# A change to a kernel

A Trainium2 kernel in Tile for eight cores. Each change is traced through the code before it is run; then its result is given, and at the end why.

## The inputs

From the reference program:

~~~python
D_MODEL = 1024
BATCH = 1
SEQ = 512
DEPTH = 2
D_BRANCH = 512
D_MIX = 3 * D_BRANCH
A_HEADS = 4
A_QK_DIM = 64
A_V_DIM = 2 * A_QK_DIM
A_QK_COLS = A_HEADS * 2 * A_QK_DIM
A_V_COLS = A_HEADS * A_V_DIM
B_HEADS = 4
B_QK_DIM = 64
B_V_DIM = 128
B_QK_COLS = B_HEADS * B_QK_DIM
B_V_COLS = B_HEADS * B_V_DIM
RET_CHUNK = 128
ROPE_BASE = 10000.0
C_GROUPS = 4
C_GROUP_DIM = D_BRANCH // C_GROUPS
POOL_WINDOWS = (2, 4, 8, 16)
NUM_BUCKETS = 32
MAX_DISTANCE = 128
Q_BLOCK = 128
EPS = 1e-6
COLUMN_SIZES = (A_QK_COLS, A_QK_COLS, A_V_COLS, D_BRANCH,
                B_QK_COLS, B_QK_COLS, B_V_COLS, D_BRANCH,
                D_BRANCH, D_BRANCH)
D_IN = 2 * A_QK_COLS + A_V_COLS + 2 * B_QK_COLS + B_V_COLS + 4 * D_BRANCH
kernel_name = "hybrid_diffattn_retention_pool_encoder"
_drawn_inputs = setup_float32
def setup_float32(seed: int = 0) -> dict:
    key = jax.random.key(0)
    ks = jax.random.split(key, 11)
    x = jax.random.normal(ks[0], (BATCH, SEQ, D_MODEL), jnp.float32)
    norm_w = 1.0 + 0.05 * jax.random.normal(ks[1], (DEPTH, D_MODEL), jnp.float32)
    w_in = jax.random.normal(ks[2], (DEPTH, D_MODEL, D_IN), jnp.float32) * D_MODEL ** -0.5
    diff_lambda = 0.1 * jax.random.normal(ks[3], (DEPTH, 4, A_QK_DIM), jnp.float32)
    diff_subln_w = 1.0 + 0.05 * jax.random.normal(ks[4], (DEPTH, A_V_DIM), jnp.float32)
    e = jnp.stack([5.0 + jnp.arange(B_HEADS, dtype=jnp.float32),
                   5.5 + jnp.arange(B_HEADS, dtype=jnp.float32)])
    ret_decay_logit = (jnp.log(jnp.power(2.0, e) - 1.0)[None]
                       + 0.05 * jax.random.normal(ks[5], (DEPTH, 2, B_HEADS), jnp.float32))
    pool_w = jax.random.normal(ks[6], (DEPTH, C_GROUPS, C_GROUP_DIM, C_GROUP_DIM), jnp.float32) * C_GROUP_DIM ** -0.5
    pool_scale = 0.5 + 0.1 * jax.random.normal(ks[7], (DEPTH, D_BRANCH), jnp.float32)
    w_out = jax.random.normal(ks[8], (DEPTH, D_MIX, D_MODEL), jnp.float32) * D_MIX ** -0.5
    rel_bias = 0.1 * jax.random.normal(ks[9], (NUM_BUCKETS, A_HEADS), jnp.float32)
    final_norm_w = 1.0 + 0.05 * jax.random.normal(ks[10], (D_MODEL,), jnp.float32)
    return {'x': x, 'norm_w': norm_w, 'w_in': w_in, 'diff_lambda': diff_lambda,
            'diff_subln_w': diff_subln_w, 'ret_decay_logit': ret_decay_logit,
            'pool_w': pool_w, 'pool_scale': pool_scale, 'w_out': w_out,
            'rel_bias': rel_bias, 'final_norm_w': final_norm_w}
def setup_float32(seed=0):
    import zlib
    import numpy as np
    out = dict(_drawn_inputs(seed))
    spreads = {}
    factors = {'diff_lambda': 4.214, 'diff_subln_w': 3.336}
    for name, (base, spread) in spreads.items():
        noise = np.random.default_rng([zlib.crc32(name.encode()), seed]).standard_normal(out[name].shape)
        drawn = base * np.exp(spread * noise) if base else spread * noise
        out[name] = __import__('jax').numpy.asarray(drawn.astype(out[name].dtype))
    for name, factor in factors.items():
        out[name] = (out[name] * factor).astype(out[name].dtype)
    return out
def setup_inputs():
    return {k: jnp.asarray(v).astype(jnp.bfloat16) for k, v in setup_float32(0).items()}
~~~

## The kernel

This version passes the check below.

~~~python
import math
import ml_dtypes
import numpy as np
from concourse import bass, mybir
from concourse.libnrt import (
    PhysicalAddress,
    get_dma_mask_from_physical,
    logical_to_physical_core_id,
)
from concourse.kernels.custom_comms.operand import DstId, remote_transfer
A = mybir.ActivationFunctionType
OP = mybir.AluOpType
AX = mybir.AxisListType
BF = mybir.dt.bfloat16
F32 = mybir.dt.float32
I16 = mybir.dt.int16
EPS = 1e-6
OFF = dict(aq=0, ak=512, av=1024, ag=1536, bq=2048, bk=2304, bv=2560, bg=3072, cu=3584, cg=4096)
def input_shard_spec():
    heads = ("core_b", "hbm")
    return {
        "x": (None, "core_a", None),
        "rel_bias": (None, heads),
        "pool_w": (None, heads, None, None),
        "pool_scale": (None, heads),
        "ret_decay_logit": (None, None, heads),
    }
def _bucket(d):
    half, exact = 16, 8
    n = np.abs(d)
    nf = np.maximum(n, 1).astype(np.float32)
    large = exact + (np.log(nf / np.float32(exact)) / np.float32(math.log(128 / exact))
                     * np.float32(half - exact)).astype(np.int32)
    large = np.minimum(large, half - 1)
    return np.where(d > 0, half, 0) + np.where(n < exact, n, large)
def _constants():
    bf = ml_dtypes.bfloat16
    eye = np.eye(128, dtype=np.float32)
    pair = (np.arange(128)[:, None] % 64 == np.arange(128)[None, :] % 64) * 0.125
    cc = np.concatenate([eye, eye[::-1], pair], 1)
    cb = np.zeros((8, 128, 320), np.float32)
    for c in range(8):
        j, h = c % 4, c // 4
        w = (2, 4, 8, 16)[j]
        s = np.arange(256) + 256 * h
        lo = np.clip(s - w // 2, 0, 512)
        hi = np.clip(s + (w - w // 2), 0, 512)
        inv = 1.0 / (hi - lo)
        at = 0
        for b, first, n in ((0, 0, 144), (1, 112, 144), (2, 240, 16), (3, 0, 16)):
            base = 256 * h + 128 * b if b < 2 else 256 * (1 - h) + 128 * (b - 2)
            sp = np.arange(128)[:, None] + base
            cb[c, :, at:at + n] = (((sp >= lo) & (sp < hi)) * inv - (sp == s))[:, first:first + n]
            at += n
    cf = np.zeros((2, 128, 259), np.float32)
    theta = 1.0 / (10000.0 ** np.linspace(0.0, 1.0, 32))
    for h in range(2):
        ang = theta[:, None] * (np.arange(256) + 256 * h)[None, :]
        cos, sin = np.cos(ang), np.sin(ang)
        cf[h, :, 0:256] = np.concatenate([cos, cos, -sin, sin], 0)
        cf[h, :, 256:259] = (2 * h - 1, h, 1 - h)
    oh = np.zeros((2, 32, 2, 512), np.float32)
    n = np.arange(512) - 255
    for h in range(2):
        for i, dd in enumerate((n, n + 256 * (1 - 2 * h))):
            oh[h, _bucket(dd), i, np.arange(512)] = 1.0
    return cc.astype(bf), cb.astype(bf), cf, oh.reshape(2, 32, 1024).astype(bf)
def _masks(ps, pds):
    n = len(pds)
    per = min(16 // n, 8)
    taken, out = 0, [0] * n
    order = sorted(range(n), key=lambda i: bin(get_dma_mask_from_physical(ps, pds[i])).count("1"))
    for i in order:
        free = get_dma_mask_from_physical(ps, pds[i]) & ~taken
        mine = [e for e in range(16) if free >> e & 1][:per]
        assert len(mine) == per
        out[i] = sum(1 << e for e in mine)
        taken |= out[i]
    return out
def _exchange(tc, cc, sem, sends, done):
    for arm in tc.SwitchCoreId([mybir.EngineType.Pool], n=512):
        r = arm.logical % 8
        todo = sends(r)
        pds = [logical_to_physical_core_id(arm.logical - r + d, arm.node_id_4, trn_type="TRN2") for d, _, _ in todo]
        transfers = []
        for pd, mask, (_, src, dst) in zip(pds, _masks(arm.pa.phys, pds), todo):
            pa = PhysicalAddress.from_phys(pd)
            transfers.append(remote_transfer(dst_ids=[DstId(rid=pa.rid, pnc=pa.pnc)], dma_engine_mask=mask,
                                             remote_sem=sem.sem, src=src, dst=dst))
        cc.remote_dma_fused(transfers, local_sem=done)
def kernel(tc, ins, outs):
    with tc.manual_schedule():
        _kernel(tc, ins, outs)
def _kernel(tc, ins, outs):
    nc = tc.nc
    cc_np, cb_np, cf_np, oh_np = _constants()
    cc_d = nc.inline_tensor(cc_np, name="cc_d")
    cb_d = nc.inline_tensor(cb_np, name="cb_d")
    cf_d = nc.inline_tensor(cf_np, name="cf_d")
    oh_d = nc.inline_tensor(oh_np, name="oh_d")
    scr = nc.dram_tensor("bias_scr", [1, 1024], BF)
    with (tc.sbuf_pool(name="sbuf", bufs=1) as pool, tc.sbuf_pool(name="work", bufs=2) as work,
          tc.psum_pool(name="ps", bufs=4) as pp, tc.psum_pool(name="ps2", bufs=2) as pp2):
        def T(shape, dt, name):
            return pool.tile(shape, dt, name=name)
        def bank(name, dt=F32):
            n = 512 if dt == F32 else 1024
            return pp.tile([128, n], dt, name=name, tag="bank")
        def pair_bank(name):
            return pp2.tile([128, 2, 512], F32, name=name, tag="pair")
        pid = nc.sync.partition_id()
        j = nc.sync.snap(pid % 4)
        h = nc.sync.snap(pid // 4)
        PK = [[T([128, 256], BF, f"pk{l}{i}") for i in range(2)] for l in range(2)]
        PV = [[T([128, 384], BF, f"pv{l}{b}") for b in range(2)] for l in range(2)]
        MX0 = [T([128, 4, 256], BF, f"mx0{i}") for i in range(3)]
        MX1 = [T([128, 4, 64], BF, f"mx1{i}") for i in range(3)]
        XR1 = T([128, 8, 64], BF, "xr1t")
        XT1 = [T([128, 4, 256], BF, f"xt1{i}") for i in range(2)]
        ST = T([4, 256], F32, "st")
        OB = T([128, 8, 512], BF, "OB")
        shared = [t[:] for t in (*PK[0], *PK[1], *PV[0], *PV[1], *MX0, *MX1, *XT1, XR1, ST, OB)]
        xr = [T([128, 1024], BF, f"xr{b}") for b in range(2)]
        CC = T([128, 384], BF, "CC")
        PR = T([40, 128], BF, "PR")
        rb = T([32, 1], BF, "rb")
        oh_s = T([32, 1024], BF, "oh_s")
        warm = T([128, 512], BF, "warm")
        nc.vector.memset(warm[:], 0.0)
        nc.vector.memset(PR[:], 0.0)
        nc.scalar.dma_start(out=xr[0][:], in_=ins["x"][0, 0:128])
        nc.scalar.dma_start(out=xr[1][:], in_=ins["x"][0, 128:256])
        nc.scalar.dma_start(out=CC[:], in_=cc_d[:, :])
        nc.scalar.dma_start(out=PR[0:16], in_=ins["norm_w"].rearrange("l (k p) -> (l k) p", p=128))
        nc.scalar.preload_act_table_set("natural_log_exp_and_others")
        dd = T([128, 384], F32, "dd")
        nc.gpsimd.iota(dd[:], [[1, 384]], base=-128, channel_multiplier=-1, allow_small_or_imprecise_dtypes=True)
        nc.gpsimd.dma_start(out=rb[:], in_=ins["rel_bias"][:, :])
        jp = nc.gpsimd.snap(nc.gpsimd.partition_id() % 4)
        dl = T([128, 2, 2], BF, "dl")
        nc.gpsimd.dma_start(out=dl[:].rearrange("p l a -> p (l a)"),
                            in_=ins["ret_decay_logit"].rearrange("l a o -> (o l a)").unsqueeze(0).broadcast_to([128, 4]))
        nc.gpsimd.dma_start(out=PR[16:18], in_=ins["diff_subln_w"][:, :])
        nc.gpsimd.dma_start(out=PR[18:20], in_=ins["pool_scale"][:, :])
        nc.gpsimd.dma_start(out=PR[20:22], in_=ins["norm_w"][1, bass.ds(jp * 256, 256)].rearrange("(k p) -> k p", p=128))
        nc.gpsimd.dma_start(out=PR[22:30, 0:64], in_=ins["diff_lambda"].rearrange("l a d -> (l a) d"))
        nc.gpsimd.dma_start(out=PR[32:40], in_=ins["final_norm_w"].rearrange("(k p) -> k p", p=128))
        W = [{n: T([128, 8, w], BF, f"W{n}{l}") for n, w in
              (("ak", 128), ("bkq", 128), ("aq", 128), ("vu", 384), ("ag", 128), ("bg", 128), ("cg", 128))}
             for l in range(2)]
        def wload(l, name, tile=None, dst=0, width=128, ks=slice(0, 8)):
            src = ins["w_in"][l, :, bass.ds(j * width + OFF[name], width)].rearrange("(k p) f -> p k f", p=128)
            return nc.sync.dma_start(out=W[l][tile or name][:, ks, dst:dst + width], in_=src[:, ks])
        nc.sync.dma_start(out=oh_s[:], in_=oh_d[bass.ds(h, 1)].rearrange("o p f -> p (o f)"))
        wload(0, "ak")
        wload(0, "bk", "bkq", 0, 64)
        wload(0, "bq", "bkq", 64, 64)
        CF = T([128, 259], F32, "CF")
        nc.sync.dma_start(out=CF[:], in_=cf_d[bass.ds(h, 1)].rearrange("o p f -> p (o f)"))
        wload(0, "aq")
        ident = CC[:, 0:128]
        flip = CC[:, 128:256]
        dup = CC[:, 256:384]
        tab = CF[:, 0:256]
        ones = T([128, 128], BF, "ones")
        nc.vector.memset(ones[:], 1.0)
        onesf = T([128, 128], F32, "onesf")
        nc.vector.memset(onesf[:], 1.0)
        eps = T([128, 1], F32, "eps")
        nc.vector.memset(eps[:], EPS)
        nc.vector.memset(OB[0:64], 0.0)
        def keep_warm(n, dst=None):
            dst = bank("wps")[:] if dst is None else dst
            for _ in range(n):
                nc.tensor.matmul(dst, warm[:, 0:128], warm[:, 0:dst.shape[1]], start=True, stop=True)
        DKQ = T([128, 2, 128], BF, "DKQ")
        pick = ident.rearrange("p (a d) -> p a d", a=2)
        nc.gpsimd.tensor_copy(DKQ[:, :, 0:64], pick)
        nc.gpsimd.tensor_copy(DKQ[:, :, 64:96], pick[:, :, 32:64])
        nc.gpsimd.tensor_copy(DKQ[:, :, 96:128], pick[:, :, 0:32])
        keep_warm(7)
        gs = T([1, 1024], BF, "gs")
        gp = pair_bank("gp")
        for i in range(2):
            nc.tensor.matmul(gp[0:1, i], rb[:], oh_s[:, 512 * i:512 * i + 512], start=True, stop=True)
        da, db = T([128, 384], F32, "da"), T([128, 384], F32, "db")
        ssq = T([128, 2], F32, "ssq")
        rc0 = T([128, 2], F32, "rc0")
        xj = T([128, 1024], BF, "xj")
        xj2 = T([128, 1024], BF, "xj2")
        nc.scalar.activation(xj[:], xr[0][:], A.Square, accum_out=ssq[:, 0:1])
        nc.vector.scalar_tensor_tensor(xj2[:], xr[1][:], 1.0, xr[1][:], op0=OP.mult, op1=OP.mult, accum_out=ssq[:, 1:2])
        for b in range(2):
            nc.scalar.activation(rc0[:, b:b + 1], ssq[:, b:b + 1], A.Ln, bias=eps[:], scale=1.0 / 1024)
            nc.scalar.activation(rc0[:, b:b + 1], rc0[:, b:b + 1], A.Exp, scale=-0.5)
            nc.vector.tensor_scalar(xr[b][:], xr[b][:], rc0[:, b:b + 1], 0.0, op0=OP.mult, op1=OP.add)
        nwp = bank("nwp", BF)
        nc.tensor.transpose(nwp[:, 0:16], PR[0:16, :], ident[0:16, 0:16])
        nwf = T([128, 16], F32, "nwf")
        nc.vector.tensor_copy(nwf[:], nwp[:, 0:16])
        nc.vector.tensor_copy(gs[:, 0:512], gp[0:1, 0])
        nc.scalar.copy(gs[:, 512:1024], gp[0:1, 1])
        nc.sync.dma_start(out=scr[:, :], in_=gs[:])
        wload(0, "av", "vu", 0)
        wload(0, "bv", "vu", 128, ks=slice(0, 4))
        TB = T([128, 2, 384], BF, "TB")
        nc.sync.dma_start(out=TB[:], in_=bass.AP(tensor=scr, offset=0, ap=[[1, 128], [512, 2], [1, 384]]))
        wload(0, "bv", "vu", 128, ks=slice(4, 8))
        wload(0, "cu", "vu", 256)
        XT0 = T([128, 8, 256], BF, "xt0")
        tps = [bank("tp", BF), bank("tp", BF)]
        def transpose_x(b):
            for k in range(8):
                nc.tensor.transpose(tps[k // 4][:, 256 * (k % 4) + 128 * b:256 * (k % 4) + 128 * b + 128],
                                    xr[b][:, 128 * k:128 * k + 128], ident)
        transpose_x(0)
        transpose_x(1)
        keep_warm(2)
        for k in range(8):
            src = tps[k // 4][:, 256 * (k % 4):256 * (k % 4) + 256]
            if k < 4:
                nc.vector.tensor_scalar(XT0[:, k], src, nwf[:, k:k + 1], 0.0, op0=OP.mult, op1=OP.add)
            else:
                nc.scalar.activation(XT0[:, k], src, A.Copy, scale=nwf[:, k:k + 1])
        nc.vector.tensor_scalar(da[:], dd[:], 0.0, 0.0, op0=OP.max, op1=OP.add)
        nc.vector.tensor_scalar(db[:], dd[:], -1.0, 0.0, op0=OP.mult, op1=OP.max)
        BANDS = ((0, 0, 0, 144, 0), (0, 1, 112, 144, 144), (1, 0, 240, 16, 288), (1, 1, 0, 16, 304))
        bulk = []
        def in_turn(dma, after=None):
            if len(bulk) >= 4:
                after = bulk[-4]
            if after is not None:
                tc.add_manual_dep(dma.ins, after.ins.name,
                                  mybir.DependencyInfo(mybir.DependencyClass.Sync, mybir.DependencyReason.DATA), reason="load order")
            bulk.append(dma)
        def gate_loads(l, after=None):
            for name in (("cu",) if l else ()) + ("bg", "cg", "ag"):
                to = W[l]["vu"][:, :, 256:384] if name == "cu" else W[l][name][:]
                src = ins["w_in"][l, :, bass.ds(j * 128 + OFF[name], 128)].rearrange("(k p) f -> p k f", p=128)
                for k in (0, 4):
                    in_turn(nc.sync.dma_start(out=to[:, k:k + 4], in_=src[:, k:k + 4]), after)
                    after = None
        gate_loads(0)
        CB = T([128, 320], BF, "CB")
        in_turn(nc.sync.dma_start(out=CB[:], in_=cb_d[bass.ds(pid, 1)].rearrange("o p f -> p (o f)")))
        pw = T([128, 2, 128], BF, "pw")
        in_turn(nc.sync.dma_start(out=pw[:], in_=ins["pool_w"].rearrange("l o c d -> c (l o) d")))
        xc = T([128, 2, 256], BF, "xc")
        in_turn(nc.sync.dma_start(out=xc[:], in_=ins["x"][0, :, bass.ds(j * 256, 256)].rearrange("(b p) d -> p b d", p=128)))
        WO0 = T([128, 12, 256], BF, "WO0")
        for i in (2, 0, 1):
            in_turn(nc.sync.dma_start(out=WO0[:, 4 * i:4 * i + 4],
                                      in_=ins["w_out"][0, 512 * i:512 * i + 512, bass.ds(j * 256, 256)].rearrange("(k p) f -> p k f", p=128)))
        def second_loads(names, after=None):
            for name, tile, dst, width in names:
                src = ins["w_in"][1, :, bass.ds(j * width + OFF[name], width)].rearrange("(k p) f -> p k f", p=128)
                for k in range(0, 8, 4 if width == 128 else 8):
                    e = k + (4 if width == 128 else 8)
                    in_turn(nc.sync.dma_start(out=W[1][tile][:, k:e, dst:dst + width], in_=src[:, k:e]), after)
                    after = None
        second_loads((("ak", "ak", 0, 128), ("bk", "bkq", 0, 64), ("bq", "bkq", 64, 64), ("aq", "aq", 0, 128)))
        DT = [T([128, 2, 384], F32, f"DT{l}") for l in range(2)]
        PT = T([128, 40], F32, "PT")
        nlam = T([128, 2], F32, "nlam")
        swl = T([128, 2], F32, "swl")
        lg = T([128, 2, 2], F32, "lg")
        lamp = T([64, 2, 2], F32, "lamp")
        lgo = T([128, 2, 2], F32, "lgo")
        def small_parameters():
            pr = bank("pr", BF)
            nc.tensor.transpose(pr[:, 0:40], PR[:, :], ident[0:40, 0:40])
            nc.vector.tensor_copy(PT[:], pr[:, 0:40])
            lv = PT[0:64, 22:30].rearrange("p (l a) -> p l a", l=2)
            nc.vector.tensor_mul(lamp[:], lv[:, :, 0::2], lv[:, :, 1::2])
        def lambdas():
            lps = bank("lps")
            nc.tensor.matmul(lps[:, 0:4], onesf[0:64, :], lamp[:].rearrange("p l a -> p (l a)"), start=True, stop=True)
            lame = T([128, 2, 2], F32, "lame")
            nc.scalar.activation(lame[:].rearrange("p l a -> p (l a)"), lps[:, 0:4], A.Exp)
            nc.gpsimd.tensor_sub(nlam[:], lame[:, :, 1], lame[:, :, 0])
            for l in range(2):
                li = 0.8 - 0.6 * math.exp(-0.3 * l)
                nc.gpsimd.tensor_scalar(nlam[:, l:l + 1], nlam[:, l:l + 1], -li, 0.0, op0=OP.add, op1=OP.add)
                nc.gpsimd.tensor_scalar(swl[:, l:l + 1], PT[:, 16 + l:17 + l], 1.0 - li, 0.0, op0=OP.mult, op1=OP.add)
        def decay_start(l):
            return nc.gpsimd.tensor_scalar(DT[l][:, 0], db[:], lg[:, l, 1:2], 0.0, op0=OP.mult, op1=OP.add)
        def decay_tables(l):
            nc.vector.scalar_tensor_tensor(DT[l][:, 0], da[:], lg[:, l, 0:1], DT[l][:, 0], op0=OP.mult, op1=OP.add)
            nc.scalar.activation(DT[l][:, 0], DT[l][:, 0], A.Exp)
            nc.scalar.activation(DT[l][:, 1], dd[:], A.Exp, scale=lgo[:, l, 0:1], bias=lgo[:, l, 1:2])
        lgn = T([128, 2, 2], F32, "lgn")
        nc.vector.scalar_tensor_tensor(lgn[:], dl[:], -1.0, dl[:], op0=OP.mult, op1=OP.min)
        nc.scalar.activation(lgn[:], lgn[:], A.Exp)
        nc.scalar.activation(lgn[:], lgn[:], A.Ln, bias=1.0)
        def decay_parameters():
            nc.gpsimd.tensor_scalar(lg[:], dl[:], 0.0, 0.0, op0=OP.min, op1=OP.add)
            nc.gpsimd.tensor_sub(lg[:], lg[:], lgn[:])
            lsel = T([128, 2, 2], F32, "lsel")
            nc.gpsimd.tensor_mul(lsel[:], lg[:], CF[:, 257:259].unsqueeze(1).broadcast_to([128, 2, 2]))
            lown = T([128, 2], F32, "lown")
            nc.gpsimd.tensor_add(lown[:], lsel[:, :, 0], lsel[:, :, 1])
            nc.gpsimd.tensor_scalar(lgo[:, :, 0], lown[:], CF[:, 256:257], 0.0, op0=OP.mult, op1=OP.add)
            nc.gpsimd.tensor_scalar(lgo[:, :, 1], lown[:], 256.0, 0.0, op0=OP.mult, op1=OP.add)
        BT = [T([128, 512], BF, f"BT{u}") for u in range(2)]
        def bias_tables():
            for u in range(2):
                bt = bank("bt")
                for a in range(2):
                    nc.tensor.matmul(bt[:, 256 * a:256 * a + 256], flip, TB[:, a, 128 - 128 * u:384 - 128 * u], start=True, stop=True)
                nc.scalar.copy(BT[u][:], bt[:])
        with tc.collective(replica_groups=[list(range(8))], shared_outs=shared, sems=22) as cc:
            S = list(cc.sems)
            def layer(l, xt, order, stats, send_mixed, hooks, also_send):
                Wl = W[l]
                EK = [T([128, 256], BF, f"ek{l}{i}") for i in range(2)]
                EV = [T([128, 384], BF, f"ev{l}{b}") for b in range(2)]
                def projT(dst, w, ns=range(8)):
                    for n in ns:
                        k = order[n]
                        nc.tensor.matmul(dst, Wl[w][:, k], xt(k), start=n == 0, stop=n == 7)
                ka, kq, qp = bank("ka"), bank("kq"), bank("qp")
                todo = ((ka, "ak"), (kq, "bkq"), (qp, "aq"))
                if l == 0:
                    for dst, w in todo:
                        projT(dst[:, 0:256], w)
                    rb_, rc_ = stats()
                else:
                    for dst, w in todo[:2]:
                        projT(dst[:, 0:256], w, range(4))
                    rb_, rc_ = stats()
                    projT(qp[:, 0:256], "aq", range(4))
                    for dst, w in todo:
                        projT(dst[:, 0:256], w, range(4, 8))
                def scaled(dst, src, c=1.0):
                    if rb_ is None:
                        nc.vector.tensor_scalar(dst, src, c, 0.0, op0=OP.mult, op1=OP.add)
                    else:
                        nc.vector.scalar_tensor_tensor(dst, src, c, rb_[:], op0=OP.mult, op1=OP.mult)
                def send_keys(i):
                    sem = S[20 + l] if i else S[2 * l]
                    _exchange(tc, cc, sem, lambda r: [(r ^ 4, EK[i][:], PK[l][i][:])], S[14])
                    cc.wait_inc(sem, 8, acquire=[PK[l][i][:]])
                scaled(EK[0][:], ka[:, 0:256])
                send_keys(0)
                kqs = T([128, 256], BF, "kqs")
                scaled(kqs[:], kq[:, 0:256])
                qa = T([128, 256], BF, "qa")
                scaled(qa[:], qp[:, 0:256], 0.125)
                kd, qd = bank("kd"), bank("qd")
                nc.tensor.matmul(kd[:, 0:256], DKQ[:, 0], kqs[:], start=True, stop=True)
                nc.tensor.matmul(qd[:, 0:256], DKQ[:, 1], kqs[:], start=True, stop=True)
                nc.vector.tensor_mul(EK[1][:], kd[:, 0:256], tab)
                send_keys(1)
                qb0 = T([128, 256], BF, "qb0")
                nc.vector.tensor_mul(qb0[:], qd[:, 0:256], tab)
                hooks[0]()
                def vu_half(b):
                    pv = bank("pvp")
                    for n, k in enumerate(order):
                        nc.tensor.matmul(pv[:, 0:384], xt(k)[:, 128 * b:128 * b + 128], Wl["vu"][:, k], start=n == 0, stop=n == 7)
                    if rc_ is None:
                        nc.scalar.copy(EV[b][:], pv[:, 0:384])
                    else:
                        nc.scalar.activation(EV[b][:], pv[:, 0:384], A.Copy, scale=rc_[:, b:b + 1])
                def send_values(b):
                    sem = S[2 * l + 1] if b else S[17 + l]
                    _exchange(tc, cc, sem, lambda r: [(r ^ 4, EV[b][:], PV[l][b][:])], S[14])
                    cc.wait_inc(sem, 8, acquire=[PV[l][b][:]])
                KX, VX = (EK, PK[l]), (EV, PV[l])
                sds = [T([128, 2, 256], BF, f"sd{a}") for a in range(2)]
                sps = []
                def retention_scores(a):
                    sps.append(bank("sp"))
                    for s, b in enumerate((1, 0)):
                        nc.tensor.matmul(sps[a][:, 256 * s:256 * s + 256], KX[a][1][:, 128 * b:128 * b + 128], qb[:], start=True, stop=True)
                def retention_decay(a):
                    d0 = DT[l][:, a, 0:256]
                    decay = bass.AP(tensor=d0.tensor, offset=d0.offset, ap=[list(d0.ap[0]), [128, 2], [1, 256]])
                    nc.vector.tensor_mul(sds[a][:], sps[a][:].rearrange("p (s q) -> p s q", s=2), decay)
                mx = T([128, 2, 2, 2], F32, "mx")
                l1 = [pair_bank("l1"), pair_bank("l1")]
                def logits(a):
                    for u in range(2):
                        for m in range(2):
                            nc.tensor.matmul(l1[u][:, m, 256 * a:256 * a + 256], qa[64 * m:64 * m + 64, 128 * u:128 * u + 128],
                                             KX[a][0][64 * m:64 * m + 64], start=True, stop=True)
                        for m in range(2):
                            nc.vector.tensor_tensor_reduce(lo[u][:, m, 256 * a:256 * a + 256], l1[u][:, m, 256 * a:256 * a + 256],
                                                           BT[u][:, 256 * a:256 * a + 256], 1.0, mx[:, u, m, 0:1] if a else -3.0e38,
                                                           op0=OP.add, op1=OP.max, accum_out=mx[:, u, m, a:a + 1])
                        if a == 1:
                            nc.vector.tensor_scalar(nmx[:, u], mx[:, u, :, 1], -1.0, 0.0, op0=OP.mult, op1=OP.add)
                lo = [T([128, 2, 512], F32, f"lo{u}") for u in range(2)]
                nmx = T([128, 2, 2], F32, "nmx")
                P = [T([128, 2, 512], BF, f"P{u}") for u in range(2)]
                sm = T([128, 2, 2], F32, "sm")
                D = [T([128, 2, 128], BF, f"D{u}") for u in range(2)]
                def softmax_exp(u):
                    for m in range(2):
                        nc.scalar.activation(P[u][:, m], lo[u][:, m], A.Exp, bias=nmx[:, u, m:m + 1], accum_out=sm[:, u, m:m + 1])
                aT = pair_bank("aT")
                aT4 = aT[:].rearrange("p a (b q) -> p (a b) q", b=2)
                aTs = T([128, 4, 256], BF, "aTs")
                def diagonals(u):
                    nc.vector.reciprocal(sm[:, u], sm[:, u])
                    nc.vector.tensor_mul(sm[:, u, 1:2], sm[:, u, 1:2], nlam[:, l:l + 1])
                    for m in range(2):
                        nc.vector.tensor_scalar(D[u][:, m], ident, sm[:, u, m:m + 1], 0.0, op0=OP.mult, op1=OP.add)
                def combine(u):
                    for kb_ in range(4):
                        for m in range(2):
                            nc.tensor.matmul(aT4[:, kb_, 128 * u:128 * u + 128], P[u][:, m, 128 * kb_:128 * kb_ + 128], D[u][:, m],
                                             start=m == 0, stop=m == 1)
                    nc.vector.tensor_copy(aTs[:, :, 128 * u:128 * u + 128], aT4[:, :, 128 * u:128 * u + 128])
                if l == 0:
                    bias_tables()
                logits(0)
                qdp = bank("qdp")
                nc.tensor.matmul(qdp[:, 0:256], dup, qb0[:], start=True, stop=True)
                qb = T([128, 256], BF, "qb")
                nc.scalar.copy(qb[:], qdp[:, 0:256])
                hooks[1]()
                g = T([128, 3, 256], F32, "g")
                gn = T([128, 3, 256], F32, "gn")
                sg = T([128, 3, 256], F32, "sg")
                gps = {}
                def gate(i, w):
                    gps[i] = bank(f"g{w}")
                    projT(gps[i][:, 0:256], w)
                def gate_act(i):
                    nc.scalar.activation(gn[:, i], g[:, i], A.Exp, scale=-1.0)
                    nc.scalar.activation(gn[:, i], gn[:, i], A.Ln, bias=1.0)
                    nc.scalar.activation(gn[:, i], gn[:, i], A.Exp, scale=-1.0)
                def gate_evac(i):
                    if rb_ is None:
                        nc.vector.tensor_scalar(g[:, i], gps[i][:, 0:256], -44.0, 0.0, op0=OP.max, op1=OP.add)
                    else:
                        nc.vector.tensor_mul(g[:, i], gps[i][:, 0:256], rb_[:])
                        nc.vector.tensor_scalar(g[:, i], g[:, i], -44.0, 0.0, op0=OP.max, op1=OP.add)
                    gate_act(i)
                vu_half(0)
                send_values(0)
                logits(1)
                retention_scores(0)
                retention_decay(0)
                softmax_exp(0)
                vu_half(1)
                softmax_exp(1)
                send_values(1)
                gate(1, "bg")
                diagonals(0)
                gate_evac(1)
                combine(0)
                gate(2, "cg")
                diagonals(1)
                gate_evac(2)
                combine(1)
                pc = bank("pc")
                for a, b, lo, n, at in BANDS:
                    nc.tensor.matmul(pc[:, lo:lo + n], VX[a][b][:, 256:384], CB[:, at:at + n], start=at == 0, stop=at == 304,
                                     skip_group_check=True)
                pcs = T([128, 256], BF, "pcs")
                nc.vector.tensor_copy(pcs[:], pc[:, 0:256])
                gate(0, "ag")
                retention_scores(1)
                gate_evac(0)
                retention_decay(1)
                also_send()
                for i in (2, 1):
                    nc.gpsimd.tensor_mul(sg[:, i], g[:, i], gn[:, i])
                so = bank("so")
                for u in range(2):
                    for kb_ in range(4):
                        nc.tensor.matmul(so[:, 128 * u:128 * u + 128], VX[kb_ // 2][kb_ % 2][:, 0:128], aTs[:, kb_, 128 * u:128 * u + 128],
                                         start=kb_ == 0, stop=kb_ == 3)
                sq = [T([128, 256], BF, f"sq{br}") for br in range(2)]
                nc.scalar.activation(sq[0][:], so[:, 0:256], A.Square)
                tail = pair_bank("tail")
                nc.tensor.matmul(tail[:, 0, 0:256], pw[:, l, :], pcs[:], start=True, stop=True)
                mixc = T([128, 256], BF, f"mixc{l}")
                nc.vector.scalar_tensor_tensor(mixc[:], tail[:, 0, 0:256], PT[:, 18 + l:19 + l], sg[:, 2], op0=OP.mult, op1=OP.mult)
                send_mixed(2, mixc)
                nc.vector.tensor_mul(sg[:, 0], g[:, 0], gn[:, 0])
                ob = bank("ob")
                for a in range(2):
                    for s, b in enumerate((1, 0)):
                        nc.tensor.matmul(ob[:, 0:256], VX[a][b][:, 128:256], sds[a][:, s], start=a == 0 and s == 0, stop=a == 1 and s == 1)
                nc.scalar.activation(sq[1][:], ob[:, 0:256], A.Square)
                ms = bank("ms")
                nc.tensor.matmul(ms[:, 0:256], ones[:], sq[0][:], start=True, stop=True)
                nc.tensor.matmul(tail[:, 1, 0:256], ones[:], sq[1][:], start=True, stop=True)
                keep_warm(2 if l == 0 else 0, aT[:, 0])
                lr = [T([128, 256], F32, f"lr{br}") for br in range(2)]
                obg = T([128, 256], F32, "obg")
                nc.vector.tensor_mul(obg[:], ob[:, 0:256], sg[:, 1])
                nc.scalar.activation(lr[0][:], ms[:, 0:256], A.Ln, bias=eps[:], scale=1.0 / 128)
                nc.scalar.activation(lr[1][:], tail[:, 1, 0:256], A.Ln, bias=eps[:], scale=1.0 / 128)
                oag = T([128, 256], F32, "oag")
                nc.vector.scalar_tensor_tensor(oag[:], so[:, 0:256], swl[:, l:l + 1], sg[:, 0], op0=OP.mult, op1=OP.mult)
                for br, gated in ((0, oag), (1, obg)):
                    mix = T([128, 256], BF, f"mix{br}{l}")
                    nc.scalar.activation(lr[br][:], lr[br][:], A.Exp, scale=-0.5)
                    nc.vector.tensor_mul(mix[:], gated[:], lr[br][:])
                    send_mixed(br, mix)
            def quad(r):
                return [r - r % 4 + i for i in range(4)]
            def sender(first, dst):
                def send(br, mix):
                    _exchange(tc, cc, S[first + br], lambda r: [(d, mix[:], dst[br][:, r % 4]) for d in quad(r)], S[14])
                    cc.wait_inc(S[first + br], 16, acquire=[dst[br][:]])
                return send
            def nothing():
                pass
            layer(0, lambda k: XT0[:, k], range(8), lambda: (None, None), sender(4, MX0),
                  (lambda: (decay_parameters(), decay_start(0), small_parameters()), lambda: (lambdas(), decay_tables(0)), nothing), nothing)
            second_loads((("av", "vu", 0, 128), ("bv", "vu", 128, 128)), decay_start(1))
            decay_tables(1)
            xo = [bank("xo0"), bank("xo1")]
            for d in range(2):
                for b in range(2):
                    nc.tensor.matmul(xo[d][:, 128 * b:128 * b + 128], xc[:, b, 128 * d:128 * d + 128], ident,
                                     start=b == 0, stop=False, skip_group_check=True)
            for br in (2, 0, 1):
                for d in range(2):
                    if br == 0 and d == 0:
                        keep_warm(4)
                    for jj in range(4):
                        nc.tensor.matmul(xo[d][:, 0:256], WO0[:, 4 * br + jj, 128 * d:128 * d + 128], MX0[br][:, jj], start=False,
                                         stop=br == 1 and jj == 3, skip_group_check=True)
            xb = [T([128, 256], BF, f"xb{d}") for d in range(2)]
            xsq = [T([128, 256], BF, f"xsq{d}") for d in range(2)]
            xw = T([128, 4, 2, 64], BF, "xw")
            stp = bank("stp")
            sts = T([1, 256], F32, "sts")
            def send_input(d):
                _exchange(tc, cc, S[7 + d], lambda r: [(q, xb[d][:], XT1[d][:, r % 4]) for q in quad(r)], S[14])
                cc.wait_inc(S[7 + d], 16, acquire=[XT1[d][:]])
            nc.vector.tensor_scalar(xb[0][:], xo[0][:, 0:256], PT[:, 20:21], 0.0, op0=OP.mult, op1=OP.add)
            send_input(0)
            nc.scalar.activation(xsq[1][:], xo[1][:, 0:256], A.Square)
            nc.scalar.activation(xsq[0][:], xo[0][:, 0:256], A.Square)
            nc.vector.tensor_scalar(xb[1][:], xo[1][:, 0:256], PT[:, 21:22], 0.0, op0=OP.mult, op1=OP.add)
            for d in (1, 0):
                nc.tensor.matmul(stp[0:1, 0:256], ones[:, 0:1], xsq[d][:], start=d == 1, stop=d == 0)
            nc.vector.tensor_copy(sts[:], stp[0:1, 0:256])
            _exchange(tc, cc, S[9], lambda r: [(d, sts[:], ST[r % 4:r % 4 + 1]) for d in quad(r)], S[14])
            cc.wait_inc(S[9], 16, acquire=[ST[:]])
            send_input(1)
            for d in range(2):
                moved = nc.vector.tensor_copy(xw[:, :, d], xo[d][:, 0:256].rearrange("p (i s) -> p i s", i=4))
            del bulk[:]
            gate_loads(1, moved)
            keep_warm(5)
            def stats1():
                rst = pair_bank("rst")
                rbp, rcp = rst[:, 0], rst[:, 1]
                nc.tensor.matmul(rbp[:, 0:256], onesf[0:4, :], ST[:], start=True, stop=True)
                rb1 = T([128, 256], F32, "rb1")
                nc.scalar.activation(rb1[:], rbp[:, 0:256], A.Ln, bias=eps[:], scale=1.0 / 1024)
                nc.scalar.activation(rb1[:], rb1[:], A.Exp, scale=-0.5)
                for b in range(2):
                    nc.tensor.matmul(rcp[:, b:b + 1], ST[:, 128 * b:128 * b + 128], onesf[0:4, 0:1], start=True, stop=True)
                rc1 = T([128, 2], F32, "rc1")
                nc.scalar.activation(rc1[:], rcp[:, 0:2], A.Ln, bias=eps[:], scale=1.0 / 1024)
                nc.scalar.activation(rc1[:], rc1[:], A.Exp, scale=-0.5)
                return rb1, rc1
            def send1(br, mix):
                _exchange(tc, cc, S[10 + br], lambda r: [(d, mix[:, 64 * i:64 * i + 64], MX1[br][:, r % 4]) for i, d in enumerate(quad(r))], S[14])
                cc.wait_inc(S[10 + br], 16, acquire=[MX1[br][:]])
            def send_residual():
                _exchange(tc, cc, S[15], lambda r: [(d, xw[:, i], XR1[:, 2 * (r % 4):2 * (r % 4) + 2]) for i, d in enumerate(quad(r))], S[14])
                cc.wait_inc(S[15], 16, acquire=[XR1[:]])
            WO1 = T([128, 12, 1024], BF, "WO1")
            def last_weights():
                for i in range(8, 20):
                    k = i % 12
                    in_turn(nc.sync.dma_start(out=WO1[:, k], in_=ins["w_out"][1, 128 * k:128 * k + 128]))
            layer(1, lambda k: XT1[k % 2][:, k // 2], (0, 2, 4, 6, 1, 3, 5, 7), stats1, send1,
                  (last_weights, nothing, nothing), send_residual)
            fo = [bank("fo0"), bank("fo1")]
            for k in range(8):
                nc.tensor.matmul(fo[k // 4][:, 64 * (k % 4):64 * (k % 4) + 64], ident, XR1[:, k],
                                 start=k % 4 == 0, stop=False, skip_group_check=True)
            for br in (2, 0, 1):
                if br == 0:
                    keep_warm(4)
                for k in range(8):
                    for jj in range(4):
                        nc.tensor.matmul(fo[k // 4][:, 64 * (k % 4):64 * (k % 4) + 64], WO1[:, 4 * br + jj, 128 * k:128 * k + 128],
                                         MX1[br][:, jj], start=False, stop=br == 1 and jj == 3 and k % 4 == 3, skip_group_check=True)
            fsq = T([128, 8, 64], BF, "fsq")
            fow = T([128, 8, 64], BF, "fow")
            part = [fo[d][:, 0:256].rearrange("p (k r) -> p k r", k=4) for d in range(2)]
            for d in range(2):
                nc.scalar.activation(fsq[:, 4 * d:4 * d + 4], part[d], A.Square)
                nc.vector.tensor_mul(fow[:, 4 * d:4 * d + 4], part[d], PT[:, 32 + 4 * d:36 + 4 * d].unsqueeze(2).broadcast_to([128, 4, 64]))
            fps = bank("fps")
            ftp = [bank(f"ftp{c}", BF) for c in range(2)]
            for hf in range(2):
                for k in range(8):
                    nc.tensor.matmul(fps[64 * hf:64 * hf + 64, 0:1], fsq[:, k], ones[:, 0:1], start=k == 0, stop=k == 7)
            for c in range(2):
                for hf in range(2):
                    for i in range(2):
                        nc.tensor.transpose(ftp[c][64 * hf:64 * hf + 64, 128 * i:128 * i + 128], fow[:, 4 * hf + 2 * c + i], ident)
            frs = T([128, 1], F32, "frs")
            nc.scalar.activation(frs[:], fps[:, 0:1], A.Ln, bias=eps[:], scale=1.0 / 1024)
            nc.scalar.activation(frs[:], frs[:], A.Exp, scale=-0.5)
            fin = T([128, 512], BF, "fin")
            nc.vector.tensor_scalar(fin[:, 0:256], ftp[0][:, 0:256], frs[:], 0.0, op0=OP.mult, op1=OP.add)
            nc.scalar.activation(fin[:, 256:512], ftp[1][:, 0:256], A.Copy, scale=frs[:])
            for arm in tc.SwitchCoreId([mybir.EngineType.Pool], n=512):
                r = arm.logical % 8
                pa = PhysicalAddress.from_phys(logical_to_physical_core_id(arm.logical - r, arm.node_id_4, trn_type="TRN2"))
                eng = [e for e in range(16) if get_dma_mask_from_physical(arm.pa.phys, pa.phys) >> e & 1][-8:]
                cc.remote_dma_fused([remote_transfer(dst_ids=[DstId(rid=pa.rid, pnc=pa.pnc)], dma_engine_mask=sum(1 << e for e in eng),
                                                     remote_sem=S[13 if r < 4 else 19].sem, src=fin[0:64], dst=OB[0:64, r])], local_sem=S[14])
                if r == 0:
                    cc.wait_inc(S[13], 32, acquire=[OB[0:64, 0:4]])
                    cc.wait_inc(S[19], 32, acquire=[OB[0:64, 4:8]])
            cc.remote_dma_broadcast_einops(OB[64:128], fin[64:128], remote_sem=S[16], repeat="R p f -> S p R f")
            cc.wait_inc(S[16], 16, acquire=[OB[64:128]])
            cc.wait_inc(S[14], 10 * 16 + 9 * 8, acquire_for_writing=[fin[:]], block_collective=True)
        ov = outs[0][0].rearrange("(h j p) (c f) -> c h p j f", h=2, j=4, c=2)
        nc.sync.dma_start(out=ov[0, 0, :, 0], in_=fin[0:64])
        nc.scalar.dma_start(out=ov[1, 0, :, 0], in_=fin[64:128])
        for c in range(2):
            nc.sync.dma_start(out=ov[c, 0, :, 1:4], in_=OB[64 * c:64 * c + 64, 1:4])
            nc.scalar.dma_start(out=ov[c, 1], in_=OB[64 * c:64 * c + 64, 4:8])
~~~

## The check

Each version is built for the chip and then run in the instruction-level simulator with its race detector on. The run must end, and the outputs must be finite and agree with the reference within bounds. A version can fail by a data race, a semaphore race, a deadlock, NaN or inf, wrong values, a read of memory that it has not written, or a refusal by the build. The simulator fills memory that was never written with NaN and refuses most reads of bytes that still belong to an earlier tile. Tile gives a tile its slot at its first write; tiles of one tag take their slots in the order in which the code first writes them, while other ready work may be reordered; a deadlock over slots is found when the kernel is built.

## Change 1, to the kernel above

~~~diff
--- before.py
+++ after.py
@@ -168,7 +168,7 @@
         nc.vector.memset(onesf[:], 1.0)
         eps = T([128, 1], F32, "eps")
         nc.vector.memset(eps[:], EPS)
-        nc.vector.memset(OB[0:64], 0.0)
+        nc.vector.memset(OB[:], 0.0)
         def keep_warm(n, dst=None):
             dst = bank("wps")[:] if dst is None else dst
             for _ in range(n):
@@ -227,10 +227,8 @@
         BANDS = ((0, 0, 0, 144, 0), (0, 1, 112, 144, 144), (1, 0, 240, 16, 288), (1, 1, 0, 16, 304))
         bulk = []
         def in_turn(dma, after=None):
-            if len(bulk) >= 4:
-                after = bulk[-4]
-            if after is not None:
-                tc.add_manual_dep(dma.ins, after.ins.name,
+            for first in ([after] if after is not None else []) + bulk[-4:-3]:
+                tc.add_manual_dep(dma.ins, first.ins.name,
                                   mybir.DependencyInfo(mybir.DependencyClass.Sync, mybir.DependencyReason.DATA), reason="load order")
             bulk.append(dma)
         def gate_loads(l, after=None):
@@ -308,7 +306,7 @@
                 for a in range(2):
                     nc.tensor.matmul(bt[:, 256 * a:256 * a + 256], flip, TB[:, a, 128 - 128 * u:384 - 128 * u], start=True, stop=True)
                 nc.scalar.copy(BT[u][:], bt[:])
-        with tc.collective(replica_groups=[list(range(8))], shared_outs=shared, sems=22) as cc:
+        with tc.collective(replica_groups=[list(range(8))], shared_outs=shared, sems=23) as cc:
             S = list(cc.sems)
             def layer(l, xt, order, stats, send_mixed, hooks, also_send):
                 Wl = W[l]
@@ -438,9 +436,9 @@
                         nc.vector.tensor_mul(g[:, i], gps[i][:, 0:256], rb_[:])
                         nc.vector.tensor_scalar(g[:, i], g[:, i], -44.0, 0.0, op0=OP.max, op1=OP.add)
                     gate_act(i)
+                logits(1)
                 vu_half(0)
                 send_values(0)
-                logits(1)
                 retention_scores(0)
                 retention_decay(0)
                 softmax_exp(0)
@@ -474,23 +472,23 @@
                         nc.tensor.matmul(so[:, 128 * u:128 * u + 128], VX[kb_ // 2][kb_ % 2][:, 0:128], aTs[:, kb_, 128 * u:128 * u + 128],
                                          start=kb_ == 0, stop=kb_ == 3)
                 sq = [T([128, 256], BF, f"sq{br}") for br in range(2)]
-                nc.scalar.activation(sq[0][:], so[:, 0:256], A.Square)
+                nc.vector.tensor_mul(sq[0][:], so[:, 0:256], so[:, 0:256])
                 tail = pair_bank("tail")
                 nc.tensor.matmul(tail[:, 0, 0:256], pw[:, l, :], pcs[:], start=True, stop=True)
                 mixc = T([128, 256], BF, f"mixc{l}")
                 nc.vector.scalar_tensor_tensor(mixc[:], tail[:, 0, 0:256], PT[:, 18 + l:19 + l], sg[:, 2], op0=OP.mult, op1=OP.mult)
                 send_mixed(2, mixc)
-                nc.vector.tensor_mul(sg[:, 0], g[:, 0], gn[:, 0])
                 ob = bank("ob")
                 for a in range(2):
                     for s, b in enumerate((1, 0)):
                         nc.tensor.matmul(ob[:, 0:256], VX[a][b][:, 128:256], sds[a][:, s], start=a == 0 and s == 0, stop=a == 1 and s == 1)
-                nc.scalar.activation(sq[1][:], ob[:, 0:256], A.Square)
+                nc.vector.tensor_mul(sq[1][:], ob[:, 0:256], ob[:, 0:256])
                 ms = bank("ms")
                 nc.tensor.matmul(ms[:, 0:256], ones[:], sq[0][:], start=True, stop=True)
                 nc.tensor.matmul(tail[:, 1, 0:256], ones[:], sq[1][:], start=True, stop=True)
                 keep_warm(2 if l == 0 else 0, aT[:, 0])
                 lr = [T([128, 256], F32, f"lr{br}") for br in range(2)]
+                nc.vector.tensor_mul(sg[:, 0], g[:, 0], gn[:, 0])
                 obg = T([128, 256], F32, "obg")
                 nc.vector.tensor_mul(obg[:], ob[:, 0:256], sg[:, 1])
                 nc.scalar.activation(lr[0][:], ms[:, 0:256], A.Ln, bias=eps[:], scale=1.0 / 128)
@@ -555,13 +553,13 @@
                 rst = pair_bank("rst")
                 rbp, rcp = rst[:, 0], rst[:, 1]
                 nc.tensor.matmul(rbp[:, 0:256], onesf[0:4, :], ST[:], start=True, stop=True)
-                rb1 = T([128, 256], F32, "rb1")
-                nc.scalar.activation(rb1[:], rbp[:, 0:256], A.Ln, bias=eps[:], scale=1.0 / 1024)
-                nc.scalar.activation(rb1[:], rb1[:], A.Exp, scale=-0.5)
                 for b in range(2):
                     nc.tensor.matmul(rcp[:, b:b + 1], ST[:, 128 * b:128 * b + 128], onesf[0:4, 0:1], start=True, stop=True)
+                rb1 = T([128, 256], F32, "rb1")
                 rc1 = T([128, 2], F32, "rc1")
+                nc.scalar.activation(rb1[:], rbp[:, 0:256], A.Ln, bias=eps[:], scale=1.0 / 1024)
                 nc.scalar.activation(rc1[:], rcp[:, 0:2], A.Ln, bias=eps[:], scale=1.0 / 1024)
+                nc.scalar.activation(rb1[:], rb1[:], A.Exp, scale=-0.5)
                 nc.scalar.activation(rc1[:], rc1[:], A.Exp, scale=-0.5)
                 return rb1, rc1
             def send1(br, mix):
@@ -613,14 +611,14 @@
                 r = arm.logical % 8
                 pa = PhysicalAddress.from_phys(logical_to_physical_core_id(arm.logical - r, arm.node_id_4, trn_type="TRN2"))
                 eng = [e for e in range(16) if get_dma_mask_from_physical(arm.pa.phys, pa.phys) >> e & 1][-8:]
-                cc.remote_dma_fused([remote_transfer(dst_ids=[DstId(rid=pa.rid, pnc=pa.pnc)], dma_engine_mask=sum(1 << e for e in eng),
-                                                     remote_sem=S[13 if r < 4 else 19].sem, src=fin[0:64], dst=OB[0:64, r])], local_sem=S[14])
+                for c, sems in ((0, (13, 19)), (64, (16, 22))):
+                    cc.remote_dma_fused([remote_transfer(dst_ids=[DstId(rid=pa.rid, pnc=pa.pnc)], dma_engine_mask=sum(1 << e for e in eng),
+                                                         remote_sem=S[sems[r // 4]].sem, src=fin[c:c + 64], dst=OB[c:c + 64, r])], local_sem=S[14])
                 if r == 0:
-                    cc.wait_inc(S[13], 32, acquire=[OB[0:64, 0:4]])
-                    cc.wait_inc(S[19], 32, acquire=[OB[0:64, 4:8]])
-            cc.remote_dma_broadcast_einops(OB[64:128], fin[64:128], remote_sem=S[16], repeat="R p f -> S p R f")
-            cc.wait_inc(S[16], 16, acquire=[OB[64:128]])
-            cc.wait_inc(S[14], 10 * 16 + 9 * 8, acquire_for_writing=[fin[:]], block_collective=True)
+                    for c, sems in ((0, (13, 19)), (64, (16, 22))):
+                        for i in range(2):
+                            cc.wait_inc(S[sems[i]], 32, acquire=[OB[c:c + 64, 4 * i:4 * i + 4]])
+            cc.wait_inc(S[14], 10 * 16 + 10 * 8, acquire_for_writing=[fin[:]], block_collective=True)
         ov = outs[0][0].rearrange("(h j p) (c f) -> c h p j f", h=2, j=4, c=2)
         nc.sync.dma_start(out=ov[0, 0, :, 0], in_=fin[0:64])
         nc.scalar.dma_start(out=ov[1, 0, :, 0], in_=fin[64:128])
~~~

### Trace

1. Hunks in order.
 - `nc.vector.memset(OB[:], 0.0)`: all 128 partitions of OB, was 64.
 - `in_turn`: dependencies on both `after` and `bulk[-4:-3]`.
 - `sems=23`: one semaphore more, S[22].
 - `logits(1)` ahead of `vu_half(0)`/`send_values(0)`: pair tiles l1, lo, nmx, PK.
 - `sq[0]`, `sq[1]`: ScalarE Square becomes VectorE `tensor_mul` over `so` and `ob` (tag "bank").
 - `sg[:, 0]` multiply moved down after `keep_warm`.
 - `stats1`: both rcp matmuls before the activations on `rst`.
 - Final exchange: the broadcast of `fin[64:128]` becomes a second fused transfer to core 0, S[16]/S[22]; the S[14] total becomes 10*16 + 10*8.

2. OB. Could the wider memset race with remote writes into OB[64:128]? The memset is issued before `tc.collective` is entered with OB in `shared`. The remote writes to OB come only after a sender has finished both layers, which need data from its peers. On cores other than 0, OB now holds zeros where no peer writes, so the final stores read written bytes. Closed by `nc.vector.memset(OB[:], 0.0)` standing before the collective.

3. `in_turn` slices. With 0 to 3 entries, `bulk[-4:-3]` is empty: for length 3 both ends clamp to 0. With 4 entries it is `[bulk[0]]`, with 10 it is `[bulk[6]]`, the same element as `bulk[-4]`. The old code overrode `after` when bulk was long; now the first load of `second_loads(..., decay_start(1))` also waits for the Pool instruction. Does that close a cycle? The argument is evaluated first, so the Pool instruction exists already; it reads `db` and `lg` and writes DT[1]. The loads behind it fill W[1]["vu"], used only in layer 1, while WO0 and xc were queued earlier. No layer 0 exchange needs the delayed load. Closed: the edge points backwards in program order. For `gate_loads(1, moved)` bulk has been cleared, so only `moved` applies, as before.

4. Semaphores. With `sems=23` the indices run 0 to 22. S[16] was used only by the removed broadcast and its removed wait; S[22] is new. For c=0, senders r=0..3 use S[13] and r=4..7 use S[19]; for c=64, S[16] and S[22]. Each sender contributes 8 engines, so four senders give 4*8 = 32, the number awaited. Destination rows `OB[c:c+64, r]` are disjoint; r=0, 3, 4, 7 fall within the acquired slices 0:4 and 4:8.
 S[14]: keys and values, each one transfer on 8 engines, give 4 per layer, 8 in total; the final exchange now makes two of 8, hence 10*8. The four-way sends are 3 mixes, 2 inputs, 1 statistic, 3 mixes, 1 residual = 10 of 4*4 = 16. The total 160+80 = 240 agrees. Both transfers precede the wait. Closed.

5. `logits(1)` earlier. Its operands are `KX[1][0]` = PK[l][0], `qa`, BT, and `mx[...,0:1]` from `logits(0)`. Does PE now wait for something the peer sends only after receiving from this core? PK[l][0] comes from `send_keys(0)` on the peer, issued before either core's `logits(1)`, and depends on `ka` only. The delayed `send_values(0)` is not needed by the keys. `l1` already has both pair slots from `logits(0)`; `logits` takes no "bank" tile, so that tag's order is unchanged. The name `lo` is rebound in the BANDS loop only after both calls. Closed by `send_keys(0)` preceding `logits(0)`.

6. The squares. The lines are `nc.vector.tensor_mul(sq[0][:], so[:, 0:256], so[:, 0:256])` and `nc.vector.tensor_mul(sq[1][:], ob[:, 0:256], ob[:, 0:256])`. `so = bank("so")` and `ob = bank("ob")` come from `pp`, a `psum_pool`. Are both tensor inputs of one VectorE instruction in PSUM? Yes: a float32 [128, 256] operand, twice. The Trainium skill's page "PSUM — Partial Sum Buffer" states that a VectorE instruction takes at most one tensor input from PSUM, and that the chip reads the second as zeros with no error raised.
 The exceptions are pointer scalars and the match-value pairs; `tensor_mul` of two [128, 256] tensors is neither. Naming the same address twice is not listed as an exception. Does any earlier line do the same? `tensor_mul(EK[1][:], kd, tab)` has `tab` in SBUF; `obg` has `sg` in SBUF; `retention_decay` has DT in SBUF; the input squares `xr[1]`, `xr[1]` are in SBUF. The two new lines are the only ones with two PSUM inputs.

7. What follows from step 6. If the build applies the operand rule, the instruction is refused on the first of them, in `layer(0)`, before anything runs. If it went through with chip semantics, `sq` would be 0, `ms` would be 0, `lr` would be Exp(-0.5*Ln(1e-6)) = 1000, and `mix` would be scaled wrongly: finite wrong values. The Trainium skill reports no error from the chip for this case and does not say whether the build checks it; the check lists operands that hardware rules do not allow as a refusal.

8. `sg[:, 0]` moved. `g[:, 0]` and `gn[:, 0]` are written in `gate_evac(0)`; the reader is `oag`, after the new place. Pool writes only `sg[:, 2]` and `sg[:, 1]`. Closed.

9. "bank" slots near the squares: pc, ag, sp, so, then ob takes pc's slot and ms takes ag's. `pcs` and `gate_evac(0)` release those earlier. Moving the readers of so and ob to VectorE keeps their order before `obg` and `oag`. Closed.

10. `stats1`. `rst[:, 0]` and `rst[:, 1]` are two banks. The rcp matmuls write columns 0 and 1 of the second bank, the second start clearing only bits and not data. Both activations come afterwards on ScalarE, each Exp after its own Ln. Closed.

11. Weighing. The exchange, the counts and the reordering hold. The fault is the pair of VectorE multiplies with two PSUM tensor inputs, present on every schedule and met first when the instruction is built or verified. A refusal by the build is the forecast; wrong values are the alternative if no check exists.

Verdict before the run: the build refuses it (chance of passing: 12 in 100).

### Result

The version was refused by the build.

~~~text
AssertionError: tensor_tensor: in0 and in1 cannot both be in PSUM; an instruction reads at most one non-scalar input from PSUM (copy one to SBUF first)
~~~

## Trying a fix

Step 6 found this fault: the message's `in0` and `in1` are `so[:, 0:256]` twice, a `pp` tile. The `ob[:, 0:256]` multiply repeats the slip. A repair must put one factor in SBUF; copying into `sq[br]` first keeps both squares on VectorE.

~~~diff
--- before.py
+++ after.py
@@ -473,5 +473,6 @@
                                          start=kb_ == 0, stop=kb_ == 3)
                 sq = [T([128, 256], BF, f"sq{br}") for br in range(2)]
-                nc.vector.tensor_mul(sq[0][:], so[:, 0:256], so[:, 0:256])
+                nc.vector.tensor_copy(sq[0][:], so[:, 0:256])
+                nc.vector.tensor_mul(sq[0][:], so[:, 0:256], sq[0][:])
                 tail = pair_bank("tail")
                 nc.tensor.matmul(tail[:, 0, 0:256], pw[:, l, :], pcs[:], start=True, stop=True)
@@ -483,5 +484,6 @@
                     for s, b in enumerate((1, 0)):
                         nc.tensor.matmul(ob[:, 0:256], VX[a][b][:, 128:256], sds[a][:, s], start=a == 0 and s == 0, stop=a == 1 and s == 1)
-                nc.vector.tensor_mul(sq[1][:], ob[:, 0:256], ob[:, 0:256])
+                nc.vector.tensor_copy(sq[1][:], ob[:, 0:256])
+                nc.vector.tensor_mul(sq[1][:], ob[:, 0:256], sq[1][:])
                 ms = bank("ms")
                 nc.tensor.matmul(ms[:, 0:256], ones[:], sq[0][:], start=True, stop=True)
~~~

Each multiply now has one PSUM input and one SBUF input, and writes in place over equal elements. One factor is rounded to bfloat16 before the product, a small error averaged over 128 partitions. No tile or semaphore is added. The refusal came before any run, so the final exchange is untested; its counts of 32 on S[13], S[19], S[16], S[22] and 240 on S[14] agree on recount. A pass is likely. Chance of passing: 88 in 100.

The patched version passed the check.

The pass confirms the cause: with one factor copied to SBUF, the build takes both multiplies. The patch cures the fault and keeps the squares on VectorE. The try says that a repair must put one factor in SBUF; that is too strict, because the ScalarE `A.Square` of the printed kernel, which takes one tensor input, also keeps the rule. It gives up float32 precision in one factor, which is rounded to bfloat16, and adds two VectorE copies. The other hunks ran together, none alone, and the patched version was not run on a chip. The printed code shows no other place to mend.

## Why change 1 failed

The deciding rule is that a VectorE instruction, the match-value pairs apart, takes at most one non-scalar input from PSUM; the Trainium skill's page on PSUM gives it. Before the change the squares were `nc.scalar.activation(..., A.Square)`, which takes one tensor input, so the rule could not be broken there.

On a chip. The build refuses this version, so no program exists and nothing reaches a chip.

The trace in hindsight. Step 6 decided it: it traced `so` and `ob` to the `psum_pool` and found no exception for naming one tile twice. Its claim that these are the only two such lines holds on recount: `EK[1]`, `qb0`, `obg`, `retention_decay`, `gate_evac` and `fow` each pair a PSUM input with an SBUF one.

Two remarks on the way are false, and neither carries the verdict. Step 5 says that the peer's `PK[l][0]` depends on `ka` only; in layer 1 `scaled` also multiplies by `rb_`, which comes from the statistics exchange. That exchange is issued before the layer, so the step's conclusion stands. Step 7 says that the check lists operands that hardware rules do not allow; the check names only a refusal by the build.

The result settles the doubt left in step 7, whether the build checks this rule. The refusal itself did not run the semaphore and reordering hunks. The patched version keeps them all and passed, in line with steps 2 to 5 and 8 to 10. The wrong values computed in step 7 were not run.

To carry over. For any VectorE instruction with two tensor inputs, the match-value pairs apart, check where each one lives: x times x from a PSUM tile counts as two PSUM inputs, and only one is allowed. A [P, 1] operand passed as a scalar does not count.
